# A change to a kernel

A Trainium2 kernel in raw Bass. Each change is traced through the code before it is run; then its result is given, and at the end why.

## The inputs

From the reference program:

~~~python
D_MODEL = 1024
BATCH = 1
SEQ = 256
DEPTH = 1
GRID_W = 64
D_MIX = D_MODEL
D_CONV = D_MIX // 2
D_ATTN = D_MIX - D_CONV
HEAD_DIM = 64
N_HEADS = D_ATTN // HEAD_DIM
CONV_WIDTH = 31
NA_ROWS = 8
NA_COLS = 16
D_FF = -(-8 * D_MODEL // (3 * 256)) * 256
D_IN = 2 * D_CONV + 3 * D_ATTN
EPS = 1e-6
DEPTH_2 = 2
CHUNK = 64
ATTN_WIDTH = D_MODEL // 2
ATTN_HEADS = ATTN_WIDTH // HEAD_DIM
ROPE_DIM = HEAD_DIM // 4
ROPE_THETA = 500000.0
IDX_HEADS = 4
IDX_DIM = 64
IDX_SCALE = (IDX_DIM ** -0.5) * (IDX_HEADS ** -0.5)
TOPK_MAX = 256
QBLOCK = 64
CONV_WIDTH_2 = D_MODEL // 2
CONV_GROUPS = 8
CONV_K = 3
N_BRANCH = 2
MLP_HIDDEN = 4 * D_MODEL
PROJ_SIZES = (ATTN_WIDTH, ATTN_WIDTH, ATTN_WIDTH, IDX_HEADS * IDX_DIM, IDX_DIM, IDX_HEADS,
              CONV_WIDTH_2, CONV_WIDTH_2, CONV_WIDTH_2, N_BRANCH * D_MODEL)
IN_COLS = sum(PROJ_SIZES)
_drawn_inputs = setup_inputs
def setup_inputs(seed=0):
    out = dict(first_inputs(seed))
    for name, value in second_inputs(seed + 1).items():
        if name != "x":
            out[name + "_2"] = value
    return out
def setup_inputs(seed=0):
    import zlib
    import numpy as np
    out = dict(_drawn_inputs(seed))
    spreads = {}
    factors = {'q_norm_g': 5.871,
     'k_norm_g': 7.095,
     'conv_ln_g': 2.86,
     'conv_ln_b': 3.057,
     'norm_final_2': 23.686,
     'rpb': 7.03,
     'norm2_g': 4.217,
     'norm_mix_2': 3.178,
     'norm_mlp_2': 9.408}
    for name, (base, spread) in spreads.items():
        noise = np.random.default_rng([zlib.crc32(name.encode()), seed]).standard_normal(out[name].shape)
        drawn = base * np.exp(spread * noise) if base else spread * noise
        out[name] = __import__('jax').numpy.asarray(drawn.astype(out[name].dtype))
    for name, factor in factors.items():
        out[name] = (out[name] * factor).astype(out[name].dtype)
    return out
~~~

## The kernel

This version passes the check below. Parts that the changes do not touch are left out, as marked.

~~~python
from contextlib import ExitStack, contextmanager
import numpy as np
import concourse.bass as bass
from concourse import mybir
F32 = mybir.dt.float32
F32R = mybir.dt.float32r
ALU = mybir.AluOpType
ACT = mybir.ActivationFunctionType
AX_X = mybir.AxisListType.X
P = 128
D = 1024
T = 256
NT = T // P
KD = D // P
HEADS, DH = 8, 64
DA = HEADS * DH
KA = DA // P
GRID_W, NA_ROWS, NA_COLS = 64, 8, 16
GRID_ROWS = T // GRID_W
TAPS = 31
RPB_COLS = 2 * NA_COLS - 1
HALF_W = GRID_W // NT
# ... lines 23 to 32 stand in the diff
LAYERS = 2
IDX_HEADS = 4
CHUNK, TOPK = 64, 64
CONV_K = 3
ROPE_HALF = 8
EPS = 1e-6
SCALE = DH ** -0.5
IDX_SCALE = (64 ** -0.5) * (IDX_HEADS ** -0.5)
OUTSIDE = -1e30
NOT_ADMISSIBLE = -1e38
TAKEN = -3e38
COLS = 256
UNIT = 2048
# ... lines 46 to 54 left out
L_TOKEN_COLS = [IQ0, 0, DA, 2 * DA]
L_COLS = [CC0, CC0 + 256, CH0, CH0 + 256, CB0, CB0 + 256] + [G0 + COLS * i for i in range(8)]
A_COLS = [512, 0, 768, 256]
A_TOKEN_COLS = [1024, 1536, 2048]
# ... lines 59 to 62 left out
L_FIRST = 8
# ... lines 64 to 67 left out
SHIFTS = 4
SHIFT_CH = P // SHIFTS
TAP_SETS = (TAPS + SHIFTS - 1) // SHIFTS
SHIFTED = SHIFTS * (TAP_SETS - 1) + T
GROUPS = KA * SHIFTS
HALF_GROUPS = GROUPS // 2
DVE_SETS = 4
DVE_TAPS = 2 * DVE_SETS * SHIFTS
# ... lines 76 to 87 left out
class Chain:
    def __init__(self, eng, sem):
        self.eng, self.sem, self.n, self.run = eng, sem, 0, 0
    def link(self, ins):
        self.n += 1
        ins.then_inc(self.sem, 1)
        self.eng.wait_ge(self.sem, self.n + self.run)
    def link_apart(self, ins, scratch):
        self.link(ins)
        self.eng.memset(scratch, 0.0)
    @contextmanager
    def loop(self, turns, per):
        with self.eng.Fori(0, turns) as i:
            n, run = self.n, self.run
            self.run = run + per * i
            yield i
            assert self.n - n == per, (self.n - n, per)
            self.n, self.run = n + per * turns, run
def build(nc, d):
    w_in = d["w_in"][0].rearrange("(k p) n -> p k n", p=P)
    w_out = d["w_out"][0].rearrange("(k p) n -> p k n", p=P)
    w_gate = d["w_gate"][0].rearrange("(k p) n -> p k n", p=P)
    w_up = d["w_up"][0].rearrange("(k p) n -> p k n", p=P)
# ... lines 111 to 122 stand in the diff
        def sb(name, shape, dt=F32):
            return ctx.enter_context(nc.sbuf_tensor(name, shape, dt))
        def sem(name):
            return ctx.enter_context(nc.semaphore(name))
        raw = sb("raw", [P, RING, UNIT])
        whi = sb("whi", [P, SPLIT, UNIT], F32R)
        wlo = sb("wlo", [P, SPLIT, UNIT], F32R)
        x = sb("x", [P, NT, D])
        xn = sb("xn", [P, 4, 512])
        uhl = sb("uhl", [P, KD, 2 * T], F32R)
        mhi = sb("mhi", [P, KD, T], F32R)
        mlo = sb("mlo", [P, KD, T], F32R)
        big = sb("big", [P, 16, T])
        qtok = sb("qtok", [P, NT, DA])
        ktok = sb("ktok", [P, NT, DA])
# ... lines 138 to 142 left out
        cu = sb("cu", [P, KA, T + 2 * PAD + 1])
        y = sb("y", [P, KA, T])
        cB = sb("cB", [P, KA, T])
        ident = sb("ident", [P, P])
# ... lines 147 to 154 left out
        ss = sb("ss", [P, 16])
        sd = sb("sd", [P, 16])
        rn = sb("rn", [P, 16])
        mx = sb("mx", [P, 4, NT])
        nmx = sb("nmx", [P, 4, NT])
        den = sb("den", [P, 4, NT])
        rden = sb("rden", [P, 4, NT])
        rni = sb("rni", [P, NT])
        rnb = sb("rnb", [P, T])
        m8 = sb("m8", [P, 8])
        apart = sb("apart", [P, 1])
# ... lines 166 to 172 stand in the diff
        xnt = xn[:].rearrange("p (t a) b -> p t (a b)", t=NT)
        expo = [xn[:, b, :].rearrange("p (t k) -> p t k", t=NT) for b in range(4)]
        grid_expo = [xn[:, b, :].rearrange("p (t r c) -> p t r c", t=NT, r=GRID_ROWS) for b in range(4)]
        iqtok = y[:, 0:2, :]
        iktok = y[:, 2, :].rearrange("p (t c) -> p t c", t=NT)
        iqT = prob[:, 0, :].rearrange("p (c t) -> p c t", c=2)
        ikT = prob[:, 1, 0:T]
        cC = qtok[:].rearrange("p a (b t) -> p (a b) t", t=T)
        cH = ktok[:].rearrange("p a (b t) -> p (a b) t", t=T)
        lnsq, lne = cC, cH
        lnsd, lnr = xn[:, 0, 0:T], xn[:, 1, 0:T]
        gfin = qT[:].rearrange("p a b -> p (a b)")
# ... lines 185 to 193 stand in the diff
        rq = itmp[:, 2, 0:16]
        kcol = itmp[:, 1, 0:DVE_SETS * SHIFTS * KA]
# ... lines 196 to 202 stand in the diff
        S_BANK, O_BANK = (acc[0], acc[1]), acc[3]
        MU, VAR, CONV_BANK = col[1], col[2], (acc[2], acc[3], col[2], col[0])
        landed = [sem(f"landed{i}") for i in range(RING)]
        w_hi = sem("w_hi")
        w_lo = sem("w_lo")
        used = sem("used")
        x_in = [sem(f"x_in{h}") for h in range(2)]
        a_low = sem("a_low")
        a_sum = sem("a_sum")
        half_in = sem("half_in")
        half_hi = sem("half_hi")
# ... lines 214 to 220 stand in the diff
        out_done = sem("out_done")
# ... lines 222 to 228 stand in the diff
        sq_done = sem("sq_done")
        sd_done = sem("sd_done")
        u_ps = sem("u_ps")
        u_hi = sem("u_hi")
        u_lo = sem("u_lo")
        evac = sem("evac")
        fevac = sem("fevac")
        flow = sem("flow")
        rn_ok = sem("rn_ok")
        diag_ok = sem("diag_ok")
        rb_ps = sem("rb_ps")
# ... lines 240 to 246 left out
        qk_ps = sem("qk_ps")
# ... lines 248 to 263 left out
        shift_in = sem("shift_in")
# ... lines 265 to 316 left out
        def rotate(eng, link, v, nh, tmp):
# ... lines 318 to 325 left out
            link(eng.tensor_tensor(x1s, x1, sin, ALU.mult))
# ... lines 327 to 329 left out
            return 4 * k + i - 3
        def turned(k, i, c):
            return 8 * k + 2 * i + c // 2 + 1
        def quarter_bank(i, c, layer):
            pair = ((acc[0], col[2]), (acc[2], col[3]), (acc[1], col[0] if layer else acc[0]),
                    (acc[3], col[1] if layer else acc[2]))[i]
            return pair[c // 2][:, c % 2 * P:c % 2 * P + P]
        def first_bank(f):
            return (acc + [col[2], col[3]] + acc)[f][:, 0:T]
        def chunk_count(k, i, c):
            return 16 * k + 4 * i + c + 1
# ... lines 341 to 349 stand in the diff
            return buf[:, 2 * s:2 * s + 2, :]
        def first_block(a):
            return isinstance(a, int) and a == 0
        def feature_dst(j):
            return (cC, cH, cB)[(j - 8) // 2][:, 2 * (j % 2):2 * (j % 2) + 2, :] if j < 14 else \
                big[:, 2 * (j - 14):2 * (j - 14) + 2, :]
        def turned_probs(a, h, kt, t0, t1):
            if first_block(a):
                at, bank = kt * T, (acc[2], col[3])[h % 2]
            elif h % 2 == 0:
                at, bank = kt * T, acc[2]
            else:
                at, bank = (T, acc[3]) if kt == 0 else (T - P, acc[2])
            return bank[:, at + t0 * P:at + t1 * P]
        def logits(h):
            return big[:, 2 * h:2 * h + 2, :].rearrange("p a b -> p (a b)")
        def keys(a, t):
            return T if first_block(a) else P * (t + 1)
        block = ctx.enter_context(nc.Block())
        @block.sync
        def _(sp):
            def load(u, src, size=UNIT, free=...):
                free = u if free is ... else free
                if free is not None and not (isinstance(u.turns, int) and u.st < RING):
                    sp.wait_ge(w_lo, free.upto(RING))
                dst = raw[:, u.slot, 0:size].rearrange("p (k n) -> p k n", n=src.shape[-1])
                sp.dma_start(dst, src).then_inc(landed[u.slot], 16)
            for h in range(2):
                cs = slice(h * 512, h * 512 + 512)
                sp.dma_start(x[:, :, cs], d["x"][0].rearrange("(t p) n -> p t n", p=P)[:, :, cs]).then_inc(x_in[h], 16)
            first = w_in[:, :, A_COLS[0]:A_COLS[0] + COLS]
            into = raw[:, 0, :].rearrange("p (k n) -> p k n", n=COLS)
            sp.dma_start(into[:, 0:KD // 2, :], first[:, 0:KD // 2, :]).then_inc(half_in, 16)
# ... lines 383 to 396 stand in the diff
            def taps_of(w, n):
                return bass.AP(tensor=d["params"].tensor, offset=(G_N + w * KA) * P,
                               ap=[[SHIFTS * KA * P, n], [SHIFT_CH, GROUPS], [1, SHIFT_CH]])
            for j in range(1, A_OUT):
                if j < len(A_COLS):
                    load(a_unit(j), w_in[:, :, A_COLS[j]:A_COLS[j] + COLS])
                else:
                    h, at = j % 2, A_TOKEN_COLS[j // 2 - 2]
                    load(a_unit(j), w_in[:, 4 * h:4 * h + 4, at:at + DA])
                if j == 1:
                    for s in range(SHIFTS):
                        n = (TAPS - s + SHIFTS - 1) // SHIFTS
                        sp.dma_start(krow[0:GROUPS * n, SHIFT_CH * s:SHIFT_CH * s + SHIFT_CH], taps_of(s, n)).then_inc(taps_in, 16)
                    sp.dma_start(crow, d["params"][G_N:G_N + DVE_SETS * SHIFTS * KA, :]).then_inc(taps_in, 16)
                    sp.dma_start(krow[GROUPS * (TAP_SETS - 1):GROUPS * TAP_SETS, SHIFT_CH * (SHIFTS - 1):P], taps_of(TAPS - 1, 1))\
# ... lines 412 to 428 stand in the diff
                if i == 0:
                    shift_store(1)
                if i == 1:
                    shift(1)
            load(a_unit(A_FF), w_gate[:, :, 0:COLS])
            load(a_unit(A_FF + 1), w_up[:, :, 0:COLS])
            with sp.Fori(0, LOOPS) as i:
                for q in range(2):
                    at = i * (2 * COLS) + (1 + q) * COLS
                    load(a_unit(A_FF + 2 + 3 * q, i), w_gate[:, :, bass.ds(at, COLS)])
                    load(a_unit(A_FF + 3 + 3 * q, i), w_up[:, :, bass.ds(at, COLS)])
                    load(a_unit(A_FF + 4 + 3 * q, i), w_down[:, bass.ds(i * 4 + 2 * q, 2), :])
            load(a_unit(A_UNITS - 1), w_down[:, 2 * FF_BLOCKS - 2:2 * FF_BLOCKS, :])
            with sp.Fori(0, LAYERS) as l:
                def of(w):
                    return w[:, bass.ds(l, 1)].rearrange("p l k n -> p (l k) n")
                for j in range(L_CONV):
                    h, at = j % 2, (L_TOKEN_COLS[j // 2] if j < L_FIRST else L_COLS[j - L_FIRST])
                    if j < L_FIRST:
                        n = IDXW if j < 2 else DA
                        load(l_unit(l, j), of(w_in2)[:, 4 * h:4 * h + 4, at:at + n], KD // 2 * n,
                             None if j == 2 else l_unit(l, 2 if j == 1 else j))
                    else:
                        load(l_unit(l, j), of(w_in2)[:, :, at:at + COLS])
                for at, w in ((L_CONV, w_conv2), (L_ATTN, w_attn2)):
                    for i in range(4):
                        load(l_unit(l, at + i), of(w)[:, :, COLS * i:COLS * i + COLS], KA * COLS)
                for i in range(4):
                    load(l_unit(l, L_MIX + i), of(w_mix2)[:, 2 * i:2 * i + 2, :])
                load(l_unit(l, L_MLP), of(w_mup2)[:, :, 0:COLS])
                with sp.Fori(0, LOOPS) as i:
                    for q in range(3):
                        load(l_unit(l, L_MLP + 1 + 2 * q, i), of(w_mup2)[:, :, bass.ds(i * (3 * COLS) + (1 + q) * COLS, COLS)])
                        load(l_unit(l, L_MLP + 2 + 2 * q, i), of(w_mdown2)[:, bass.ds(i * 6 + 2 * q, 2), :])
                load(l_unit(l, L_UNITS - 1), of(w_mdown2)[:, 2 * MLP_BLOCKS - 2:2 * MLP_BLOCKS, :])
            sp.wait_ge(w_lo, A_UNITS + LAYERS * L_UNITS - 2)
            sp.dma_start(gfin, d["norm_final_2"].partition_broadcast(P)).then_inc(gfin_in, 16)
            for t, h, ready in ((0, 1, fin), (0, 0, fin_act), (1, 1, fin)):
                sp.wait_ge(ready, t + 1)
                cs = slice(h * 512, h * 512 + 512)
                sp.dma_start(d["out"][0, t * P:(t + 1) * P, cs], xnt[:, t, cs]).then_inc(out_done, 16)
            sp.wait_ge(out_done, 2 * 16 * NT)
        @block.tensor
        def _(pe):
# ... lines 473 to 476 left out
            def token_half(u, h, banks, n=DA, k=None, between=None):
                wh, wl = (w[:, u.buf, 0:KD // 2 * n].rearrange("p (k n) -> p k n", n=n) for w in (whi, wlo))
                pe.wait_ge(w_hi, u.upto())
# ... lines 480 to 512 left out
            def wide_features(u, n, between=None):
                pe.wait_ge(w_hi, u.upto())
# ... lines 515 to 520 left out
            def wide_features_after(k, u, n):
                pe.wait_ge(w_hi, u.upto())
# ... lines 523 to 531 left out
            def first_features(u):
                for h in range(2):
                    pe.wait_ge((half_hi, w_hi)[h], 1)
# ... lines 535 to 558 left out
            def turn_quarter(k, i, layer=False):
                t, h = QUARTERS[i]
                pe.wait_ge(x_new, quarter_count(k, i))
                for c in range(4):
# ... lines 563 to 565 left out
                    tr = pe.transpose(quarter_bank(i, c, layer), x[:, t, f * P:f * P + P], ident[:])
                    if c % 2:
                        tr.then_inc(u_ps, 1)
            def last_rows(parts, k=None, ready=None, layer=False):
                for i, (t, h) in enumerate(FINAL if k is None else QUARTERS):
                    tok, cs = slice(t * P, t * P + P), slice(h * 512, h * 512 + 512)
                    for n, (u, hi_in, lo_in) in enumerate(parts):
# ... lines 573 to 600 left out
            def parameter_transposes():
                pe.wait_ge(par_in, 16)
                pe.transpose(col[0][:, 0:G_N], grow[0:G_N, :], ident[0:G_N, 0:G_N]).then_inc(par_ps, 1)
            def tap_transposes():
                pe.wait_ge(taps_in, 16 * (SHIFTS + 2))
                pe.transpose(acc[2][:, 0:TAP_SETS * GROUPS], krow[:], ident[:])
                n = DVE_SETS * SHIFTS * KA
                pe.transpose(acc[2][:, P:P + n], crow, ident[0:n, 0:n]).then_inc(kx_ps, 1)
            def turn(tok, n, by_halves=False):
                for b in range(2):
                    bank = acc[2 * n + b]
                    for c in range(2):
                        for t in range(NT):
                            f = 2 * b + c
                            out = bank[:, c * T + t * P:c * T + t * P + P]
                            if by_halves:
                                out = bank[:, c * T:c * T + T].rearrange("d (h r c) -> d r h c", h=NT, r=GRID_ROWS)[:, 2 * t:2 * t + 2, :, :]
                            tr = pe.transpose(out, tok[:, t, f * P:f * P + P], ident[:])
                    tr.then_inc(qk_ps, 1)
            def score_pair(a, p):
                pe.wait_ge(qk_T, 4 * a + 4)
                if p >= 1:
                    pe.wait_ge(s_max, HEADS * a + 2 * p)
                for t in range(NT):
                    n = keys(a, t)
                    for e in range(2):
                        off = DH * e
                        mm = pe.matmul(S_BANK[e][:, t * T:t * T + n], qT[off:off + DH, p, t * P:t * P + P],
                                       kT[off:off + DH, p, 0:n], start=True, stop=True)
                        if t == NT - 1:
# ... lines 631 to 649 stand in the diff
                pe.wait_ge(p_ok, HEADS * a + h + 1)
                if h >= 2:
                    pe.wait_ge(p_T, HEADS * a + h - 1)
                for kt in range(NT):
                    for t in range(NT):
                        if kt * P >= keys(a, t):
                            continue
                        tr = pe.transpose(turned_probs(a, h, kt, t, t + 1), expo[h % 4][:, t, kt * P:kt * P + P], ident[:])
                tr.then_inc(p_ps, 1)
            def value_pair(a, p):
                pe.wait_ge(p_T, HEADS * a + 2 * p + 2)
                if p >= 1:
                    pe.wait_ge(o_lo, HEADS // 2 * a + p)
                for kt in range(NT):
                    t0 = 0 if kt * P < keys(a, 0) else P
                    for e in range(2):
                        off, h = DH * e, 2 * p + e
                        probs = prob[:, e, kt * T + t0:kt * T + T]
                        if first_block(a):
                            probs = probs.rearrange("k (t r c) -> k r t c", t=NT, r=GRID_ROWS)
# ... lines 670 to 673 left out
            pe.wait_ge(consts, 4)
            keep_warm(WARM_START)
            parameter_transposes()
            for f in range(KD):
# ... lines 678 to 681 left out
                for t in range(NT):
                    tr = pe.transpose(first_bank(f)[:, t * P:t * P + P], x[:, t, f * P:f * P + P], ident[:])
                tr.then_inc(u_ps, 1)
            def convolve(c):
                first = DVE_SETS if c < 2 else 0
                for g in range(first, TAP_SETS):
                    for q in range(SHIFTS):
                        mm = pe.matmul(CONV_BANK[c][SHIFT_CH * q:SHIFT_CH * q + SHIFT_CH, 0:T], kst[2 * (c % 2) + q // 2][:, g, q % 2, :],
                                       shifted[:, SHIFTS * (c % 2) + q, SHIFTS * g:SHIFTS * g + T], start=g == first, stop=g == TAP_SETS - 1)
                mm.then_inc(conv_ps, 1)
            for j in range(A_OUT):
# ... lines 693 to 714 left out
                if j == 7:
                    pe.wait_ge(kst_ok, 1)
                    pe.wait_ge(shift_in, 16 * 2 * SHIFTS)
                    convolve(0)
                    convolve(1)
                if j == 7 or j == 8:
# ... lines 721 to 724 left out
                    turn((qtok, ktok)[n], n, n == 0)
# ... lines 726 to 732 left out
            for p in range(HEADS // 2 - 1):
# ... lines 734 to 738 left out
                if p == 0:
                    pe.wait_ge(kst_ok, 2)
                    pe.wait_ge(shift_in, 2 * 16 * 2 * SHIFTS)
# ... lines 742 to 762 left out
            def conv_rows(i):
                pe.wait_ge(w_hi, a_unit(A_OUT + 2 + i).upto())
# ... lines 765 to 789 left out
            for l in range(LAYERS):
                k = 2 + 2 * l
                for j in range(L_CONV):
# ... lines 793 to 806 left out
                    if j == 3:
                        pe.wait_ge(idx_tok, 2 * l + 2)
                        for c in range(2):
                            for t in range(NT):
                                pe.transpose(acc[0][:, c * T + t * P:c * T + t * P + P],
                                             iqtok[:, t, c * P:c * P + P], ident[:])
                        for t in range(NT):
                            tr = pe.transpose(acc[1][:, t * P:t * P + P], iktok[:, t, :], ident[:])
# ... lines 815 to 826 left out
                    if j == 6:
                        pe.wait_ge(lgt_sb, IDX_HEADS * l + IDX_HEADS)
                        pe.wait_ge(rope_tok, 2 * l + 1)
                        turn(qtok, 0)
                    if j == 7:
                        pe.wait_ge(rope_tok, 2 * l + 2)
                        turn(ktok, 1)
# ... lines 834 to 886 left out
        def _(act):
            chain = Chain(act, act_chain)
            def split(u, size=UNIT):
# ... lines 890 to 892 left out
                act.activation(whi[:, u.buf, 0:size], raw[:, u.slot, 0:size], ACT.Copy).then_inc(w_hi, 1)
            def raw_hi(k, gain, at, middle=None, layer=False):
                for i, (t, h) in enumerate(QUARTERS):
                    if i == 2 and middle:
                        middle()
                    for c in range(4):
# ... lines 899 to 901 left out
                        act.activation(uhi[:, f, t * P:t * P + P], quarter_bank(i, c, layer), ACT.Copy,
                                       scale=gain[:, at + f:at + f + 1]).then_inc(u_hi, 1)
            def squares(k):
# ... lines 905 to 909 left out
                for t in range(NT):
                    junk = xnt[:, t, :] if isinstance(k, int) and k == 0 else big[:, 4 * t:4 * t + 4, :].rearrange("p a b -> p (a b)")
# ... lines 912 to 918 left out
            def exps(a, h):
                act.wait_ge(s_max, HEADS * a + h + 1)
                for t in range(NT):
                    p = grid_probs(h, t) if first_block(a) else expo[h % 4][:, t, 0:keys(a, t)]
                    act.activation(p, p, ACT.Exp, bias=nmx[:, h % 4, t:t + 1], accum_out=den[:, h % 4, t:t + 1]).then_inc(s_exp, 1)
            def copy_probs(a, h):
                act.wait_ge(p_ps, HEADS * a + (h if first_block(a) else h // 2 * 2 + 1) + 1)
                if h >= 2:
                    act.wait_ge(o_ps, HEADS * a + h - 1)
                if first_block(a):
# ... lines 929 to 940 left out
            def copy_turned(a, n, dst, gain=1.0):
                for b in range(2):
                    act.wait_ge(qk_ps, 4 * a + 2 * n + b + 1)
# ... lines 944 to 951 left out
            def split_half(h):
                cs = slice(h * UNIT // 2, h * UNIT // 2 + UNIT // 2)
                act.wait_ge((half_in, landed[0])[h], 16)
                act.activation(whi[:, 0, cs], raw[:, 0, cs], ACT.Copy).then_inc((half_hi, w_hi)[h], 1)
# ... lines 956 to 961 left out
            act.wait_ge(consts, 4)
# ... lines 963 to 974 left out
            for j in range(A_OUT):
                u = a_unit(j)
                n = (j - 6) // 2
                if j == 6 or j == 8:
                    act.wait_ge(evac, j // 2 - 2)
                    act.activation(xn[:, 0:2, :], (qtok, ktok)[n][:], ACT.Square).then_inc(qsq, 1)
# ... lines 981 to 995 left out
                if j == 0:
                    act.wait_ge(kx_ps, 1)
                    act.activation(kx[:], acc[2][:, 0:TAP_SETS * GROUPS], ACT.Copy).then_inc(kx_sb, 1)
                    act.activation(kcol, acc[2][:, P:P + DVE_SETS * SHIFTS * KA], ACT.Copy).then_inc(kx_sb, 1)
# ... lines 1000 to 1004 left out
                elif j in (5, 7, 9):
# ... lines 1006 to 1009 left out
                    evacuate_tokens(u, j // 2, (qtok, ktok, vtok)[j // 2 - 2])
# ... lines 1011 to 1084 left out
            for l in range(LAYERS):
# ... lines 1086 to 1093 left out
                for j in range(L_CONV):
# ... lines 1095 to 1122 left out
                    elif j in (3, 5, 7):
                        evacuate_tokens(u, j // 2 + 1, (qtok, ktok, vtok)[j // 2 - 1])
                    elif j >= L_FIRST:
                        act.wait_ge(used, u.upto())
                        if j in (8, 10):
                            act.wait_ge(qk_ps, 4 * (1 + l) + j - 6)
# ... lines 1129 to 1135 left out
                for j in range(L_CONV, L_MLP):
# ... lines 1137 to 1143 left out
                    if j < L_MIX:
                        f = 2 * (j - L_CONV) + (KD if j < L_ATTN else -KD)
                        act.activation(big[:, f:f + 2, :], big[:, f:f + 2, :], ACT.Sigmoid).then_inc(gate_ok, 1)
                    if j > L_ATTN and j <= L_MIX:
                        i = j - L_ATTN - 1
                        act.wait_ge(merge_rd, 8 * l + 4 + i + 1)
                        act.activation(uhi[:, 2 * i:2 * i + 2, :], big[:, 2 * i:2 * i + 2, :], ACT.Copy).then_inc(g_hi, 1)
# ... lines 1151 to 1175 left out
            def final_square(i):
                t, h = FINAL[i]
                act.wait_ge(x_new, quarter_count(last, i))
                act.activation(big[:, 2 * i:2 * i + 2, :].rearrange("p a b -> p (a b)"), x[:, t, h * 512:h * 512 + 512], ACT.Square,
# ... lines 1180 to 1201 left out
        def _(dve):
            chain = Chain(dve, dve_chain)
            link = chain.link
            def split(u, size=UNIT):
                dve.wait_ge(w_hi, u.upto())
                dve.tensor_tensor(wlo[:, u.buf, 0:size], raw[:, u.slot, 0:size], whi[:, u.buf, 0:size].bitcast(F32),
                                  ALU.subtract).then_inc(w_lo, 1)
            def split_part(u, h):
                cs = slice(h * UNIT // 2, h * UNIT // 2 + UNIT // 2)
                dve.wait_ge(w_hi, u.upto())
                ins = dve.tensor_tensor(wlo[:, u.buf, cs], raw[:, u.slot, cs], whi[:, u.buf, cs].bitcast(F32), ALU.subtract)
# ... lines 1213 to 1226 left out
            def raw_norm(k, gain, at, unit, scaled, middle=None, layer=False):
                def lo(i):
                    t, h = QUARTERS[i]
                    tok = slice(t * P, t * P + P)
                    for c in range(4):
# ... lines 1232 to 1234 left out
                        dve.scalar_tensor_tensor(ulo[:, f, tok], quarter_bank(i, c, layer),
                                                 gain[:, at + f:at + f + 1], uhi[:, f, tok].bitcast(F32),
# ... lines 1237 to 1244 left out
                if unit:
                    residual(k, 3, unit, scaled)
                if middle:
                    middle()
                lo(2)
                lo(3)
            def inverse(count):
                dve.wait_ge(sd_done, count)
                link(dve.reciprocal(rn[:, 0:NT], sd[:, 0:NT]))
                for t in range(NT):
                    out = dve.tensor_scalar(diag[:, t, :], ident[:], rn[:, t:t + 1], float(DA), ALU.mult, ALU.mult)
# ... lines 1256 to 1261 stand in the diff
                for t in range(NT):
                    n = keys(a, t)
                    out, scores, add = expo[h % 4][:, t, 0:n], S_BANK[h % 2][:, t * T:t * T + n], wk[:, t, 0:n]
                    if first_block(a):
                        out, add = grid_probs(h, t), bias(t, h)
                        scores = S_BANK[h % 2][:, t * NKEYS:t * NKEYS + NKEYS].rearrange("p (r c) -> p r c", r=GRID_ROWS)
                    ins = dve.tensor_tensor_reduce(out, scores, add, 1.0, OUTSIDE * 1e6, ALU.add, ALU.max, mx[:, h % 4, t:t + 1])
                    if t == NT - 1:
                        link(ins)
                dve.tensor_scalar(nmx[:, h % 4, :], mx[:, h % 4, :], -1.0, None, ALU.mult).then_inc(s_max, 1)
            def softmax_norm(a, h):
                dve.wait_ge(s_exp, NT * (HEADS * a + h + 1))
                link(dve.reciprocal(rden[:, h % 4, :], den[:, h % 4, :]))
                for t in range(NT):
# ... lines 1276 to 1278 left out
                    if t == 0:
                        link(ins)
# ... lines 1281 to 1285 left out
            def split_half(h):
                cs = slice(h * UNIT // 2, h * UNIT // 2 + UNIT // 2)
                dve.wait_ge((half_hi, w_hi)[h], 1)
                dve.tensor_tensor(wlo[:, 0, cs], raw[:, 0, cs], whi[:, 0, cs].bitcast(F32), ALU.subtract)\
                    .then_inc((half_lo, w_lo)[h], 1)
            def conv_taps():
                n = 0
                for w in range(DVE_SETS * SHIFTS):
                    for c in range(2):
# ... lines 1295 to 1297 left out
                        if w == 0:
                            ins = dve.tensor_scalar(y[:, c, :], cu[:, c, 0:T], tap,
                                                    gcol[:, G_DWB + c:G_DWB + c + 1], ALU.mult, ALU.add)
                        else:
                            ins = dve.scalar_tensor_tensor(y[:, c, :], cu[:, c, w:w + T], tap, y[:, c, :],
# ... lines 1303 to 1315 left out
            def gated(i):
# ... lines 1317 to 1320 left out
                dve.tensor_tensor(cu[:, 2 * i:2 * i + 2, PAD:PAD + T], vtok[:, 1, :].rearrange("p (c t) -> p c t", c=2),
                                  rnb[:].unsqueeze(1).broadcast_to([P, 2, T]), ALU.mult).then_inc(glu, 1)
                dve.wait_ge(glu, i + 1)
            def tap_stationaries(half):
                if half == 0:
                    dve.wait_ge(kx_sb, 1)
                    dve.wait_ge(consts, 4)
                    for s in range(SHIFTS):
                        at = slice(SHIFT_CH * s, SHIFT_CH * s + SHIFT_CH)
                        ins = dve.tensor_copy(mask32[at, :], ident[at, at])
                    link(ins)
                kxv = kx[:].rearrange("p (g r) -> p g r", r=GROUPS)
                for n, out in enumerate(kst):
                    r = HALF_GROUPS * half + 2 * n
                    g = 0 if half else DVE_SETS
                    shape = [P, TAP_SETS - g, 2, SHIFT_CH]
                    ins = dve.tensor_tensor(out[:, g:TAP_SETS, :, :], kxv[:, g:TAP_SETS, r:r + 2].unsqueeze(3).broadcast_to(shape),
                                            mask32.unsqueeze(1).unsqueeze(1).broadcast_to(shape), ALU.mult)
                link(ins)
                for n, out in enumerate(kst):
                    ins = dve.memset(out[SHIFT_CH * (SHIFTS - 1):P, TAP_SETS - 1, :, :], 0.0)
# ... lines 1342 to 1350 left out
            def channel_sum(src, dst):
                link(dve.tensor_tensor(dst[:, 0:2, :], src[:, 0:2, :], src[:, 2:4, :], ALU.add))
                dve.tensor_tensor(dst[:, 2, :], dst[:, 0, :], dst[:, 1, :], ALU.add).then_inc(ln_sum, 1)
            def norm_probs(h):
                dve.wait_ge(s_exp, NT * (h + 1))
                link(dve.reciprocal(rden[:, h % 4, :], den[:, h % 4, :]))
# ... lines 1357 to 1359 left out
            dve.memset(zeros[:], 0.0).then_inc(consts, 1)
            dve.memset(eps[:], EPS).then_inc(consts, 1)
            dve.memset(ones[:], 1.0 / DA).then_inc(consts, 1)
            link(dve.memset(cu[:], 0.0))
# ... lines 1364 to 1374 left out
            for j in range(A_OUT):
# ... lines 1376 to 1390 left out
                if j in (6, 8):
                    n = (j - 6) // 2
                    tok = (qtok, ktok)[n][:].rearrange("p t (h d) -> p (t h) d", d=DH)
# ... lines 1394 to 1397 left out
                    link(dve.reciprocal(rq, sd[:]))
# ... lines 1399 to 1402 left out
                if j == 1:
                    tap_stationaries(0)
                if j == 2:
                    dve.wait_ge(kx_sb, 2)
                for _ in range(TAPS_AT[j]):
                    next(taps)
                if j == 7:
                    conv_evac(0)
                    conv_evac(1)
                if j == 8:
                    tap_stationaries(1)
# ... lines 1414 to 1420 stand in the diff
            for p in range(HEADS // 2):
                for e in range(2):
                    h = 2 * p + e
                    if h != HEADS - 2:
                        norm_probs(h)
                    if h + 2 < HEADS:
                        softmax_max(0, h + 2)
                if p == 0:
                    split(a_unit(A_OUT + 1))
                if p == 3:
                    dve.wait_ge(ln_sq, 2)
# ... lines 1432 to 1454 left out
            link(dve.reciprocal(lnr[:, 0:P], lnsd[:, 0:P]))
            o_split(0, 3)
            link(dve.reciprocal(lnr[:, P:T], lnsd[:, P:T]))
# ... lines 1458 to 1514 left out
            link(swish(0, 1))
# ... lines 1516 to 1531 left out
            for l in range(LAYERS):
                n0 = A_TOKENS + L_TOKENS * l
                def feature_evac(j):
# ... lines 1535 to 1538 left out
                    link(dve.tensor_tensor(dst, wide[(j + 1) % 2][:, :, 0:T], dst, ALU.add))
# ... lines 1540 to 1546 left out
                for j in range(L_CONV):
# ... lines 1548 to 1555 left out
                    if j == 1:
                        dve.wait_ge(evac, n0 + 1)
                        rotate(dve, link, iqtok.rearrange("p t (h d) -> p t h d", d=64), IDX_HEADS, itmp).then_inc(idx_tok, 1)
                        dve.wait_ge(idx_tok, 2 * l + 1)
                    if j == 2:
                        link(rotate(dve, link, iktok[:, :, 0:64].rearrange("p t (h d) -> p t h d", d=64), 1, itmp))
                        dve.tensor_copy(iktok[:, :, 64:128], iktok[:, :, 0:64]).then_inc(idx_tok, 1)
                    if j == 5:
                        for h in range(IDX_HEADS):
                            dve.wait_ge(lgt_sb, IDX_HEADS * l + h + 1)
                            for t in range(NT):
                                n = P * (t + 1)
                                out, lgt, wt = wk[:, t, 0:n], logits(h)[:, P + t * P:P + t * P + n], iw[:, t, h:h + 1]
                                if h == 0:
                                    link(dve.tensor_scalar(out, lgt, wt, None, ALU.mult))
                                else:
                                    link(dve.scalar_tensor_tensor(out, lgt, wt, out, ALU.mult, ALU.add))
                        dve.memset(wk[0:CHUNK, 0, CHUNK:P], NOT_ADMISSIBLE)
                        dve.memset(wk[:, 0, P:T], 0.0)
                        link(dve.memset(wk[0:CHUNK, 1, P + CHUNK:T], NOT_ADMISSIBLE))
# ... lines 1576 to 1580 left out
                    if j == 12:
                        dve.tensor_scalar(wk[:], wk[:], -2e38, OUTSIDE, ALU.is_ge, ALU.mult).then_inc(mask_ok, 1)
# ... lines 1583 to 1588 left out
                for j in range(L_CONV, L_MLP):
# ... lines 1590 to 1596 left out
                    if L_ATTN < j <= L_MIX:
# ... lines 1598 to 1600 left out
                        dve.tensor_tensor(ulo[:, f, :], big[:, f, :], uhi[:, f, :].bitcast(F32), ALU.subtract)\
                            .then_inc(g_lo, 1)
                    if j < L_ATTN:
                        i = j - L_CONV
                        g = big[:, KD + 2 * i:KD + 2 * i + 2, :]
# ... lines 1606 to 1608 left out
                    elif j < L_MIX:
                        i = j - L_ATTN
                        m = big[:, 2 * i:2 * i + 2, :]
                        dve.wait_ge(gate_ok, 8 * l + 4 + i + 1)
                        dve.wait_ge(used, l_unit(l, j).upto())
                        link(dve.tensor_tensor(m, col[(i + 2) % 4][:].rearrange("p (c t) -> p c t", c=2), m, ALU.mult))
                        dve.tensor_tensor(m, m, big[:, KD + 2 * i:KD + 2 * i + 2, :], ALU.add).then_inc(merge_rd, 1)
                raw_norm(3 + 2 * l, lg, LG_MLP, l_unit(l, L_MLP - 1), False)
                def square(s, n, count):
                    h = mlp_h[s].rearrange("p (c t) -> p c t", c=2)
                    dve.wait_ge(ff_act, count)
                    link(dve.tensor_tensor(h, wide[n][:, :, 0:T], h, ALU.add))
# ... lines 1621 to 1636 left out
                link(dve.tensor_scalar(sd[:, 0:NT], ss[:, 0:NT], 1.0 / D, EPS, ALU.mult, ALU.add))
                link(dve.reciprocal(rn[:, 0:NT], sd[:, 0:NT]))
# ... lines 1639 to 1658 left out
                if i == 2:
                    row_factor(0)
            row_part(1)
            scaled_half(0)
            row_factor(1)
            scaled_half(1)
        @block.gpsimd
        def _(pool):
            chain = Chain(pool, pool_chain)
            link = chain.link
            tmp = [rtmp[:, 0:2, :].rearrange("p a b -> p (a b)"), rtmp[:, 2:4, :].rearrange("p a b -> p (a b)")]
# ... lines 1670 to 1691 stand in the diff
                for n, tok in enumerate((qtok, ktok)):
                    pool.wait_ge(evac, n0 + 2 + n)
                    rotate(pool, link, tok[:].rearrange("p t (h d) -> p t h d", d=DH), HEADS, rtmp).then_inc(rope_tok, 1)
                    pool.wait_ge(rope_tok, 2 * l + n + 1)
                pool.wait_ge(lg_ok, l + 1)
                pool.wait_ge(fevac, A_FEATURES + L_FEAT * l + 4)
                link(pool.tensor_tensor(cu[:, :, CONV_K - 1:CONV_K - 1 + T], cC, cH, ALU.mult))
                for w in range(CONV_K):
                    for c in range(KA):
                        tap = lg[:, LG_CONV + w * KA + c:LG_CONV + w * KA + c + 1]
                        out = y[:, c, :] if w == 0 else tmp[c % 2]
                        link(pool.tensor_tensor(out, cu[:, c, w:w + T], tap.broadcast_to([P, T]), ALU.mult))
                        if w:
                            link(pool.tensor_tensor(y[:, c, :], y[:, c, :], out, ALU.add))
# ... lines 1706 to 1711 left out
_MATRICES = ["x", "w_in", "rpb", "w_out", "w_gate", "w_up", "w_down", "w_in_2", "w_attn_out_2", "w_conv_out_2",
# ... lines 1713 to 1717 left out
def parameter_rows(inputs):
# ... lines 1719 to 1721 left out
    first = [rows(inputs[name]) for name in ("norm1_g", "norm2_g", "dw_bias", "conv_ln_g", "conv_ln_b")]
    layers = [rows(inputs[name][l]) for l in range(LAYERS) for name in ("norm_mix_2", "norm_mlp_2", "conv_w_2")]
    return np.concatenate(first + qk + layers + [rows(inputs["dw_kernel"])])
def kernel(**inputs):
# ... lines 1726 to 1729 left out
    for name in _MATRICES:
        a = np.ascontiguousarray(inputs[name])
        arrays[f"in_{name}"] = a
        d[name] = nc.dram_tensor(f"in_{name}", a.shape, F32, kind="ExternalInput").ap()
    arrays["in_rope"] = rope_table()
    d["rope"] = nc.dram_tensor("in_rope", arrays["in_rope"].shape, F32, kind="ExternalInput").ap()
    arrays["in_params"] = parameter_rows(inputs)
    d["params"] = nc.dram_tensor("in_params", arrays["in_params"].shape, F32, kind="ExternalInput").ap()
    d["out"] = nc.dram_tensor("out", (1, T, D), F32, kind="ExternalOutput").ap()
    d["skew"] = nc.dram_tensor("skew", (HEADS, 2 * GRID_ROWS - 1, GRID_W, GRID_W), F32).ap()
    build(nc, d)
    return run(nc, [arrays], core_ids=[0]).results[0]["out"]
~~~

## The check

Each version is built for the chip and then run in the instruction-level simulator with its race detector on. The run must end, and the outputs must be finite and agree with the reference within bounds. A version can fail by a data race, a semaphore race, a deadlock, NaN or inf, wrong values, a read of memory that it has not written, or a refusal by the build. The simulator fills memory that was never written with NaN and refuses most reads of bytes that still belong to an earlier tile. The race detector takes semaphore waits and drains, with what follows from them, as order. Queue order serves between TensorE's matmuls and transposes, except in the row-tile case below; on another engine it does not order a compute instruction's write after an earlier compute instruction's read, whatever the distance. It also counts as data races, when nothing orders them, two engines on one PSUM bank and 32-partition quadrant, reads included; two matmuls from different row tiles of one tiling mode into one bank and quadrant; and two Pool instructions in which different Q7 cores both read or both write the same 16 partitions, the cores being counted from each operand's start partition. A wait on an engine's compute instruction covers its earlier compute instructions. Most reads of SBUF or PSUM bytes last written under another tensor's name are refused, padding included.

## Change 1, to the kernel above

~~~diff
--- before.py
+++ after.py
@@ -23,10 +23,16 @@
 KEY_COLS = HALF_W + NA_COLS // 2
 KEY_STEP = GRID_W - KEY_COLS
 NKEYS = GRID_ROWS * KEY_COLS
-BIAS_BACK = HALF_W - KEY_STEP
-BIAS_RUN = (GRID_ROWS - 1) * RPB_COLS + KEY_COLS + BIAS_BACK
-BIAS_ROW = BIAS_RUN + 1
-SKEW_RUN = BIAS_RUN + (GRID_ROWS - 1) * RPB_COLS
+SHIFTS_FREE = KEY_STEP + 1
+LEFT = NA_COLS // 2
+RIGHT = NA_COLS // 2 - 1
+TABLE_ROWS = LEFT + SHIFTS_FREE + RIGHT
+STEPS = 2 * GRID_ROWS - 1
+TABLE_ROW = STEPS * KEY_COLS
+STRIP = KEY_STEP + TABLE_ROW
+TABLE_AT = HEADS * STRIP
+TABLE_SIZE = TABLE_AT + HEADS * TABLE_ROWS * TABLE_ROW
+BIAS_HEADS = 3
 PAD = TAPS // 2
 D_FF = 2816
 D_MLP = 4096
@@ -111,12 +117,14 @@
     w_down = d["w_down"][0].rearrange("(k p) n -> p k n", p=P)
     def per_layer(name):
         return d[name].rearrange("l (k p) n -> p l k n", p=P)
-    skewed = bass.AP(tensor=d["skew"].tensor, offset=0,
-                     ap=[[HALF_W * SKEW_RUN, HEADS], [SKEW_RUN, HALF_W], [1, SKEW_RUN]])
+    table_fill = bass.AP(tensor=d["skew"].tensor, offset=0, ap=[[TABLE_SIZE // P, P], [1, TABLE_SIZE // P]])
+    def strips(at, dims):
+        return bass.AP(tensor=d["skew"].tensor, offset=at, ap=[[STRIP, HEADS]] + dims)
+    def table(at, dims):
+        return bass.AP(tensor=d["skew"].tensor, offset=TABLE_AT + at, ap=[[TABLE_ROWS * TABLE_ROW, HEADS]] + dims)
     half_cu = T + 2 * PAD + 1
     rows_cu = 2 * half_cu
-    scratch = [bass.AP(tensor=d["skew"].tensor, offset=at, ap=[[rows_cu, P], [half_cu, 2], [1, half_cu]])
-               for at in (HEADS * HALF_W * SKEW_RUN, HEADS * HALF_W * SKEW_RUN + P * rows_cu)]
+    scratch = bass.AP(tensor=d["skew"].tensor, offset=TABLE_SIZE, ap=[[rows_cu, P], [half_cu, 2], [1, half_cu]])
     w_in2, w_attn2, w_conv2 = per_layer("w_in_2"), per_layer("w_attn_out_2"), per_layer("w_conv_out_2")
     w_mix2, w_mup2, w_mdown2 = per_layer("w_mix_out_2"), per_layer("w_mlp_up_2"), per_layer("w_mlp_down_2")
     with ExitStack() as ctx:
@@ -166,7 +174,6 @@
         eps = sb("eps", [P, 1])
         qg = sb("qg", [P, 1])
         zeros = sb("zeros", [P, 512], mybir.dt.bfloat16)
-        ident16 = sb("ident16", [P, P], mybir.dt.bfloat16)
         rtmp = sb("rtmp", [P, 4, NT * HEADS * ROPE_HALF])
         itmp = sb("itmp", [P, 4, NT * IDX_HEADS * ROPE_HALF])
         uhi, ulo = uhl[:, :, 0:T], uhl[:, :, T:2 * T]
@@ -185,9 +192,9 @@
         ff_e = [xn[:, 0, :], xn[:, 1, :]]
         ff_h = [xn[:, 2, :], xn[:, 3, :]]
         diag = rtmp[:, 0:2, :]
-        spread = big[:].rearrange("p a b -> p (a b)")[:, HEADS * BIAS_ROW:HEADS * BIAS_ROW + HALF_GROUPS * SHIFTED]
-        mask_at = HEADS * BIAS_ROW + HALF_GROUPS * SHIFTED
-        wmask = big[:].rearrange("p a b -> p (a b)")[:, mask_at:mask_at + NT * NKEYS // 2].bitcast(mybir.dt.bfloat16)            .rearrange("p (t r c) -> p t r c", t=NT, r=GRID_ROWS)
+        spread_at = BIAS_HEADS * NT * NKEYS
+        spread = big[:].rearrange("p a b -> p (a b)")[:, spread_at:spread_at + HALF_GROUPS * SHIFTED]
+        outside = spread[:, 0:TABLE_SIZE // P]
         shifted = spread.rearrange("p (r x) -> p r x", r=HALF_GROUPS)
         mask32 = itmp[:, 0, 0:SHIFT_CH]
         crow = qtok[0:DVE_SETS * SHIFTS * KA, 0, 0:P]
@@ -196,7 +203,8 @@
         kst = [v.rearrange("p a b -> p (a b)").rearrange("p (g r m) -> p g r m", g=TAP_SETS, r=2)
                for v in (cB[:, 0:2, :], cB[:, 2:4, :], wk[:], rtmp[:])]
         mlp_h = [xn[:, 0, :], xn[:, 1, :], xn[:, 2, :]]
-        bias_run = big[:].rearrange("p a b -> p (a b)")[:, 0:HEADS * BIAS_ROW].rearrange("p (h x) -> p h x", h=HEADS)
+        bias_tab = [v.rearrange("p a b -> p (a b)")[:, 0:n * NT * NKEYS].rearrange("p (h t x) -> p h t x", h=n, t=NT)
+                    for v, n in ((big[:], BIAS_HEADS), (qtok[:], BIAS_HEADS), (ktok[:], HEADS - 2 * BIAS_HEADS))]
         acc = [ctx.enter_context(nc.psum_tensor(f"acc{i}", [P, 512], F32)) for i in range(4)]
         wide = [ctx.enter_context(nc.psum_tensor(f"wide{i}", [P, 2, 512], F32)) for i in range(2)]
         col = [wide[i // 2][:, i % 2, :] for i in range(4)]
@@ -214,7 +222,10 @@
         half_lo = sem("half_lo")
         par_in = sem("par_in")
         rope_in = sem("rope_in")
-        skew_in = sem("skew_in")
+        outside_ok = sem("outside_ok")
+        fill_out = sem("fill_out")
+        strips_in = sem("strips_in")
+        table_in = sem("table_in")
         shift_out = sem("shift_out")
         bias_in = sem("bias_in")
         gfin_in = sem("gfin_in")
@@ -222,7 +233,6 @@
         consts = sem("consts")
         par_ps = sem("par_ps")
         par_sb = sem("par_sb")
-        wmask_ok = sem("wmask_ok")
         edges_ok = sem("edges_ok")
         acc_ok = sem("acc_ok")
         x_new = sem("x_new")
@@ -341,9 +351,7 @@
         def feature_count(k, f):
             return chunk_count(k, 1 + 2 * (f // 4), f % 4)
         def bias(t, h):
-            at = BIAS_BACK if t == 0 else 0
-            first = bias_run[:, h, at:at + 1]
-            return bass.AP(tensor=first.tensor, offset=first.offset, ap=[first.ap[0], [RPB_COLS, GRID_ROWS], [1, KEY_COLS]])
+            return bias_tab[h // BIAS_HEADS][:, h % BIAS_HEADS, t, :].rearrange("p (r c) -> p r c", r=GRID_ROWS)
         def grid_probs(h, t):
             return grid_expo[h % 4][:, t, :, KEY_STEP * t:KEY_STEP * t + KEY_COLS]
         def mid(buf, s):
@@ -383,14 +391,18 @@
             sp.dma_start(into[:, KD // 2:KD, :], first[:, KD // 2:KD, :]).then_inc(landed[0], 16)
             def shift_store(half):
                 sp.wait_ge(glu, half + 1)
-                sp.dma_start(scratch[half], cu[:, 2 * half:2 * half + 2, :]).then_inc(shift_out, 16)
+                if half:
+                    sp.wait_ge(shift_in, 16 * 2 * SHIFTS)
+                sp.dma_start(scratch, cu[:, 2 * half:2 * half + 2, :]).then_inc(shift_out, 16)
             def shift(half):
                 sp.wait_ge(shift_out, 16 * (half + 1))
                 if half:
                     sp.wait_ge(conv_ps, 2)
+                else:
+                    sp.wait_ge(fill_out, 16)
                 for s in range(SHIFTS):
                     for c in range(2):
-                        src = bass.AP(tensor=d["skew"].tensor, offset=scratch[half].offset + c * half_cu + s,
+                        src = bass.AP(tensor=d["skew"].tensor, offset=TABLE_SIZE + c * half_cu + s,
                                       ap=[[rows_cu, SHIFT_CH], [SHIFT_CH * rows_cu, SHIFTS], [1, SHIFTED]])
                         sp.dma_start(shifted[SHIFT_CH * s:SHIFT_CH * s + SHIFT_CH, SHIFTS * c:SHIFTS * c + SHIFTS, :], src)\
                             .then_inc(shift_in, 16)
@@ -412,17 +424,8 @@
                         .then_inc(taps_in, 16)
                 if j == 8:
                     shift_store(0)
-                    rh, rw = d["rpb"].shape[2:]
-                    runs = bass.AP(tensor=d["rpb"].tensor, offset=(NA_ROWS - GRID_ROWS) * rw + NA_COLS - 1 - BIAS_BACK,
-                                   ap=[[rh * rw, HEADS], [-1, HALF_W], [1, SKEW_RUN]])
-                    sp.dma_start(skewed, runs).then_inc(skew_in, 16)
                 if j == 9:
                     shift(0)
-                    sp.wait_ge(skew_in, 16)
-                    for r in range(GRID_ROWS):
-                        at = (GRID_ROWS - 1 - r) * RPB_COLS
-                        sp.dma_start(bias_run[HALF_W * r:HALF_W * r + HALF_W, :, 0:BIAS_RUN],
-                                     skewed[:, :, at:at + BIAS_RUN].rearrange("h q x -> q h x")).then_inc(bias_in, 16)
                     sp.dma_start(rope[:], d["rope"].rearrange("(t p) n -> p t n", p=P)).then_inc(rope_in, 16)
             for i, r in enumerate(A_OUT_ROWS):
                 load(a_unit(A_OUT + i), w_out[:, 2 * r:2 * r + 2, :])
@@ -631,19 +634,15 @@
                             mm.then_inc(s_ps, 1)
             def grid_scores(p):
                 if p == 0:
-                    pe.wait_ge(wmask_ok, 4 * GRID_ROWS + 1)
                     pe.wait_ge(qk_T, 4)
                 else:
                     pe.wait_ge(s_max, 2 * p)
-                for e in range(2):
-                    pe.matmul(S_BANK[e][:, 0:NT * NKEYS], ident16[:], wmask.rearrange("p t r c -> p (t r c)"),
-                              start=True, stop=False)
                 for t in range(NT):
                     for e in range(2):
                         at = slice(DH * e, DH * e + DH)
                         k = kT[at, p, :].rearrange("d (r c) -> d r c", r=GRID_ROWS)[:, :, KEY_STEP * t:KEY_STEP * t + KEY_COLS]
                         mm = pe.matmul(S_BANK[e][:, t * NKEYS:t * NKEYS + NKEYS], qT[at, p, t * P:t * P + P], k,
-                                       start=False, stop=t == NT - 1)
+                                       start=True, stop=True)
                         if t == NT - 1:
                             mm.then_inc(s_ps, 1)
             def turn_probs(a, h):
@@ -1256,6 +1255,8 @@
                 out.then_inc(diag_ok, 1)
             def softmax_max(a, h):
                 dve.wait_ge(s_ps, HEADS * a + h + 1)
+                if first_block(a) and h % BIAS_HEADS == 0:
+                    dve.wait_ge(bias_in, 16 * NT * GRID_ROWS * (h // BIAS_HEADS + 1))
                 if h >= 4:
                     dve.wait_ge(p_ps, HEADS * a + h - 3)
                 dve.memset(apart[:], 0.0)
@@ -1414,7 +1415,6 @@
                     dve.wait_ge(conv_sb, 2)
                     for _ in range(LATE_TAPS):
                         next(taps)
-            dve.wait_ge(bias_in, 16 * GRID_ROWS)
             softmax_max(0, 0)
             softmax_max(0, 1)
             split(a_unit(A_OUT))
@@ -1670,22 +1670,44 @@
             link(pool.memset(ident[:], 0.0))
             pool.affine_select(out=ident[:], in_=ident[:], compare_op=ALU.not_equal, fill=1.0, base=0,
                                pattern=[[-1, P]], channel_multiplier=1).then_inc(consts, 1)
-            link(pool.memset(wmask, 0.0))
-            half = NA_COLS // 2
-            for r in range(GRID_ROWS):
-                left, right = (wmask[HALF_W * r:HALF_W * r + HALF_W, t, :, :] for t in range(NT))
-                for i, (v, c0, c1, base, step) in enumerate(((left, 0, KEY_STEP, half, 1), (left, NA_COLS, KEY_COLS, half - 1 - NA_COLS, -1),
-                                              (right, 0, KEY_STEP, 0, 1), (right, 0, KEY_COLS, NA_COLS - 1, -1))):
-                    pool.affine_select(out=v[:, :, c0:c1], in_=v[:, :, c0:c1], compare_op=ALU.is_ge, fill=OUTSIDE, base=base,
-                                       pattern=[[0, GRID_ROWS], [step, c1 - c0]], channel_multiplier=-step).then_inc(wmask_ok, 1)
-                    pool.wait_ge(wmask_ok, 4 * r + i + 1)
-            pool.wait_ge(consts, 4)
-            pool.tensor_copy(ident16[:], ident[:]).then_inc(wmask_ok, 1)
+            pool.memset(outside, OUTSIDE).then_inc(outside_ok, 1)
+            rh, rw = d["rpb"].shape[2:]
+            def rpb(cols, dims):
+                return bass.AP(tensor=d["rpb"].tensor, offset=(NA_ROWS - GRID_ROWS) * rw + cols, ap=[[rh * rw, HEADS]] + dims)
+            steps, window = [rw, STEPS], [1, NA_COLS]
+            pool.wait_ge(outside_ok, 1)
+            pool.wait_ge(w_hi, 2)
+            pool.dma_start(table_fill, outside).then_inc(fill_out, 16)
+            pool.wait_ge(fill_out, 16)
+            pool.dma_start(strips(KEY_STEP, [[KEY_COLS, STEPS], window]), rpb(RIGHT, [steps, window])).then_inc(strips_in, 16)
+            for m in range(LEFT):
+                pool.dma_start(table(m * TABLE_ROW, [[KEY_COLS, STEPS], window]), rpb(NA_COLS - 1 - m, [steps, window])).then_inc(table_in, 16)
+            for m in range(RIGHT):
+                pool.dma_start(table((LEFT + SHIFTS_FREE + m) * TABLE_ROW + KEY_STEP, [[KEY_COLS, STEPS], window]),
+                               rpb(RIGHT - 1 - m, [steps, window])).then_inc(table_in, 16)
+            pool.wait_ge(strips_in, 16)
+            pool.dma_start(table(LEFT * TABLE_ROW, [[TABLE_ROW, SHIFTS_FREE], [1, TABLE_ROW]]),
+                           strips(KEY_STEP, [[-1, SHIFTS_FREE], [1, TABLE_ROW]])).then_inc(table_in, 16)
+            pool.wait_ge(table_in, 16 * (LEFT + RIGHT + 1))
+            def bias_load(group):
+                h0, out = group * BIAS_HEADS, bias_tab[group]
+                for r in range(GRID_ROWS):
+                    for t in range(NT):
+                        src = bass.AP(tensor=d["skew"].tensor,
+                                      offset=TABLE_AT + h0 * TABLE_ROWS * TABLE_ROW + t * LEFT * TABLE_ROW + (GRID_ROWS - 1 - r) * KEY_COLS,
+                                      ap=[[TABLE_ROW, HALF_W], [TABLE_ROWS * TABLE_ROW, out.shape[1]], [1, NKEYS]])
+                        load = pool.dma_start(out[HALF_W * r:HALF_W * r + HALF_W, :, t, :], src)
+                        load.then_inc(bias_in, 16)
+            bias_load(0)
+            pool.wait_ge(qk_ps, 2)
+            bias_load(1)
             pool.wait_ge(qss, 2)
             for t in range(NT):
                 edge = slice(KEY_COLS, GRID_W) if t == 0 else slice(0, KEY_STEP)
                 pool.memset(xn[:].rearrange("p b (t r c) -> p b t r c", t=NT, r=GRID_ROWS)[:, :, t, :, edge], 0.0)\
                     .then_inc(edges_ok, 1)
+            pool.wait_ge(qk_ps, 4)
+            bias_load(2)
             pool.wait_ge(rope_in, 16)
             with chain.loop(LAYERS, POOL_LINKS) as l:
                 n0 = A_TOKENS + L_TOKENS * l
~~~

### Trace

1. The diff in order.
   - Constants: SHIFTS_FREE, LEFT, RIGHT, TABLE_ROWS, STEPS, TABLE_ROW, STRIP, TABLE_AT, TABLE_SIZE and BIAS_HEADS replace the run constants.
   - DRAM `skew`: a fill view, strips, a table and one `scratch` in place of two.
   - SBUF: `ident16` and `wmask` go. `spread` moves to `big` from `spread_at`, `outside` aliases its head, and `bias_tab` lies in `big`, `qtok` and `ktok`.
   - Semaphores: `outside_ok`, `fill_out`, `strips_in`, `table_in` are added; `skew_in`, `wmask_ok` are removed; `bias_in` gets new counts.
   - `bias()` indexes `bias_tab` by head.
   - SP: `shift_store` and `shift` gain waits; the run loads leave.
   - PE: `grid_scores` drops its mask matmul and uses `start=True, stop=True`.
   - DVE: `bias_in` is awaited inside `softmax_max`, at heads 0, 3, 6.
   - Pool: builds the table by DMA, then runs three `bias_load` groups.

2. Sizes. HALF_W = 32, KEY_COLS = 40, KEY_STEP = 24, NKEYS = 160. SHIFTS_FREE = 25, TABLE_ROWS = 8+25+7 = 40, TABLE_ROW = 7*40 = 280, STRIP = 304, TABLE_AT = 2432, TABLE_SIZE = 2432+8*11200 = 92032 = 128*719. `scratch` adds 128*574 = 73472, ending at 165504, below 8*7*64*64 = 229376. In `big`, `bias_tab[0]` takes 0..959 and `spread` 960..3231 of 4096; `outside` is 960..1678. `bias_tab[1]` needs 960 of 1024 in `qtok`, `bias_tab[2]` 640 in `ktok`. Everything fits.

3. Are the table values right? For an interior query column q the window is keys q-8..q+7, so rpb columns are 7..22; the strip copies 16 from `rpb(RIGHT, ...)`, RIGHT = 7. Row LEFT+s reads the strip from 24-s, which puts the window at s..s+15. For s = 0 that is q = 8 (or q = 32 when t = 1, keys from 24); s = 24 gives t = 1, q = 56, relative 24..39. The last read element is 24+279 = 303. Left row m starts at rpb column 15-m, correct for q = m. Right row m starts at 6-m at relative column 24, correct for q = 57+m, keys 48..63.

4. Are query rows right? `(GRID_ROWS - 1 - r) * KEY_COLS` starts at step 3-r, and four steps of 40 give key rows 0..3. For r = 0 this reads 120..279, for r = 3 it reads 0..159. Row start t*8 gives table rows 0..31 and 8..39. Partitions 32r..32r+31 match. Values agree, with OUTSIDE everywhere else from the fill.

5. Ordering while the table is built. `pool.memset(outside, OUTSIDE)` increments `outside_ok`, awaited before the fill DMA; Pool waits `fill_out` 16 before writing strips and edge rows. `strips_in` 16 precedes the free-row copy. `table_in` receives 8+7+1 = 16 DMAs and the only wait is 16*16, the full total, so no subset can satisfy it. `shift(0)` waits `fill_out` before overwriting the bytes of `outside`. DRAM regions of the table and `scratch` are disjoint.

6. Shared `scratch`. `shift_store(1)` waits `shift_in` at 16*2*4 = 128, the whole of the first eight reads, before rewriting. `shift(1)` waits `shift_out` 32, and its store was issued only after the first store had been awaited. The wait at 128 by PE precedes `conv_ps`, which gates the second eight. This closes.

7. PE scores. Each t writes columns t*160..t*160+159 once, so a fresh start per t loses no sum: as the Trainium skill says of PSUM, `first_mm` clears bits, not data. The two row tiles e = 0, 1 go to different banks. No bias product remains in PSUM, and DVE now adds the mask through the table. This closes.

8. Reuse of `qtok` and `ktok`. `bias_load(1)` follows `qk_ps` 2, the end of `turn(qtok, ...)`; `bias_load(2)` follows `qk_ps` 4, the end of `turn(ktok, ...)`. The ACT squares precede these through the DVE scaling. `lnsq` and `lne` also alias these two tensors; the lines that first write them during attention are left out, so their order against head 5's and head 7's bias reads cannot be read here.

9. `bias_in`. Each group issues 4*2 = 8 DMAs with `load.then_inc(bias_in, 16)`: 128 per group, 384 in all. DVE waits `16 * NT * GRID_ROWS * (h // BIAS_HEADS + 1)`: 128 at head 0, 256 at head 3, 384 at head 6. Can increments of group 1 count towards the wait for 128? Between `bias_load(0)` and `bias_load(1)` Pool executes only `pool.wait_ge(qk_ps, 2)`.

10. Does `qk_ps` imply that group 0 has landed? It comes from the PE transposes at j = 7. The printed waits on that path concern token scaling, taps and shifts. The one printed consumer of `bias_in` is `softmax_max`, first called after DVE's whole A_OUT loop. So group 1 may be issued with group 0 still in flight, and the same holds for group 2 behind `qk_ps` 4. No completion wait on `bias_in` stands on Pool.

11. Could one queue make the completions come in order? The Trainium skill on DMA says the opposite: engines finish independently, nothing orders DMAs across the 16 engines, and two in-flight DMAs sharing a semaphore can pass an intermediate wait early. Each load here spans 32 partitions, so several engines take part. For example, early engine completions of group 1's loads can fill the count to 128 while part of a 32-partition block of `bias_tab[0]` is missing. The wait at 256 has the same fault against group 2. Only 384 is exact.

12. Remaining engine rules: Pool issues plain F32 DMAs between DRAM and SBUF with contiguous last dims, about 96 runs per bias load; no transpose or cast is involved. The memset of `outside` is a plain SBUF write. None of these conflicts with a rule.

13. Weighing. The table, its addresses and the score path are consistent. The fault is that one semaphore counts three DMA groups while DVE waits on partial totals, with nothing ordering group 1 after group 0's landing. It rests on program structure, so a detector should find it on any schedule, before the bias data are relied on. The consequent read of `bias_tab` is unordered too, but the ambiguous wait is the root and is met first. The forecast is a semaphore race on `bias_in`.

Verdict before the run: it fails with a semaphore race (chance of passing: 7 in 100).

### Result

The version failed with a semaphore race.

~~~text
SemaphoreRace: DVE (I-6953) waits for semaphore $123 bias_in >= 128, which can be met by Pool (I-8636) (incremented it to 16), Pool (I-8637) (incremented it to 32), Pool (I-8638) (incremented it to 48), Pool (I-8639) (incremented it to 64), Pool (I-8640) (incremented it to 80), Pool (I-8641) (incremented it to 96), Pool (I-8642) (incremented it to 112), Pool (I-8643) (incremented it to 128) and also by Pool (I-8652) (incremented it to 256), Pool (I-8657) (incremented it to 272), Pool (I-8658) (incremented it to 288), Pool (I-8659) (incremented it to 304), Pool (I-8660) (incremented it to 320), Pool (I-8661) (incremented it to 336), Pool (I-8662) (incremented it to 352), Pool (I-8663) (incremented it to 368): on hardware the wait may pass after either.
~~~

## Trying a fix

Steps 9 to 11 found this: the wait is DVE's head 0 `bias_in` >= 128, and I-8652 to I-8663 are Pool loads of later groups. A repair can order each group after its predecessor's landing; a Pool wait inside `bias_load` covers the waits at 128 and 256.

~~~diff
--- before.py
+++ after.py
@@ -1692,4 +1692,6 @@
             def bias_load(group):
                 h0, out = group * BIAS_HEADS, bias_tab[group]
+                if group:
+                    pool.wait_ge(bias_in, 16 * NT * GRID_ROWS * group)
                 for r in range(GRID_ROWS):
                     for t in range(NT):
~~~

Pool now waits for 128 before group 1 and 256 before group 2, so later increments follow those that DVE counts at 128 and 256; 384 is the full total. No deadlock arises, since issued loads land without DVE's help. The remaining risk is a hidden data race: `lnsq` and `lne` alias `qtok` and `ktok`, and their first writes during attention are left out. No space or semaphore is added. Chance of passing: 77 in 100.

The patched version passed the check.

The run confirms that Pool's two waits inside `bias_load` close the race; the aliasing of `lnsq` and `lne`, named as a risk, raised no complaint. The patched version was not run on a chip. The patch cures the fault: groups 1 and 2 are issued only once the group before has landed. "I-8652 to I-8663" is too wide: I-8653 to I-8656 are not in the message.

## Why change 1 failed

Where DMA loads share a semaphore, an increment left uncounted by a wait for at least a count is safe only if ordered after that wait or after the increments it counted. The Trainium skill on DMA engines gives the chip side: loads in flight on one semaphore can satisfy an intermediate wait early, so `softmax_max` could read `bias_tab` before it lands. Before the change, four loads fed `bias_in`, awaited once at their full total of 64.

The trace in hindsight. Steps 9 to 11 decided it.

One side count is false. Step 12: "about 96 runs per bias load" holds for groups 0 and 1 (32 partitions by 3 heads); group 2 has 2 heads, so 64 runs. The same step's "between DRAM and SBUF" is also not true of every Pool DMA: the strip and table DMAs, 1 + 16 = 17, go from DRAM to DRAM. Neither slip touches the verdict.

Step 8 left open the order of `lnsq` and `lne` against the bias reads, on left-out lines. The patched version keeps that aliasing and passed, which settles the doubt for the checker only. Step 10 rested partly on left-out lines for the path to `qk_ps`; the message, listing later groups as able to meet the wait, agrees with it. The unordered `bias_tab` read of step 13 is not in the message.

To carry over. When groups of DMA loads share a completion semaphore and a consumer waits on partial totals, check that the increments of each later group are ordered after that wait or after the increments it counts. A wait by the issuer for the earlier groups' full count, before it issues the next group, gives that order; a semaphore for each group removes the need for it.
